# Expert-gate diagonals moved from the Scalar engine to the Vector engine in the PEER accumulation pipeline

A Trainium2 kernel in raw Bass, reviewed for correctness before it was run.

## The reference

~~~python
import jax, jax.numpy as jnp
from jax import lax
import numpy as np
D_MODEL = 1024
BATCH = 1
SEQ = 512
DEPTH = 2
DEC_BATCH = 8
DEC_SEQ = 1
PAST_LEN = 1024
PAGE_SIZE = 128
N_EVEN = (DEPTH + 1) // 2
N_ODD = DEPTH // 2
D_CONV = D_MODEL // 2
CONV_W = 3
N_HEADS_B = 8
HEAD_DIM_B = (D_MODEL // 2) // N_HEADS_B
D_ATT = N_HEADS_B * HEAD_DIM_B
DILATED_PAIRS = ((128, 1), (512, 4), (2048, 16))
WINDOW_MAX = max(w for w, _ in DILATED_PAIRS)
ATT_BLOCK = 128
NEG_INF = -1e30
POOL_WINDOWS = (2, 4, 8, 16)
POOL_GROUP = D_MODEL // len(POOL_WINDOWS)
POOL_STATE = max(POOL_WINDOWS) - 1
PEER_HEADS = 8
PEER_QDIM = 256
PEER_HALF = PEER_QDIM // 2
N_KEYS = 128
N_EXPERTS = N_KEYS * N_KEYS
PEER_TOPK = 16
PEER_CHUNK = 256
NORM_EPS = 1e-6
kernel_name = 'hybrid_conv_dilated_pool_peer_step'
def rms_norm(x, g):
    x32 = x.astype(jnp.float32)
    r = lax.rsqrt(jnp.mean(x32 * x32, axis=-1, keepdims=True) + NORM_EPS)
    return (x32 * r).astype(x.dtype) * g
def split_projection(h, w_in):
    p = h @ w_in
    cuts = [D_CONV, 2 * D_CONV, 3 * D_CONV, 3 * D_CONV + D_ATT, 3 * D_CONV + 2 * D_ATT]
    return jnp.split(p, cuts, axis=-1)
def gated_short_conv(gate_b, u_hist, conv_w):
    T = gate_b.shape[1]
    y = conv_w[0] * u_hist[:, 0:T]
    for i in range(1, CONV_W):
        y = y + conv_w[i] * u_hist[:, i:i + T]
    return gate_b * y
def to_heads(t):
    return t.reshape(t.shape[0], t.shape[1], N_HEADS_B, HEAD_DIM_B)
def dilated_branch_prompt(q, k, v, window, dil):
    b, S, H, hd = q.shape
    n_back = window // dil
    L = S // dil
    nb = -(-L // ATT_BLOCK)
    pad_end = nb * ATT_BLOCK - L
    def residues(t):
        return t.reshape(b, L, dil, H, hd).transpose(0, 2, 1, 3, 4).reshape(b * dil, L, H, hd)
    qb = jnp.pad(residues(q), ((0, 0), (0, pad_end), (0, 0), (0, 0))).reshape(b * dil, nb, ATT_BLOCK, H, hd)
    def band(t):
        tb = jnp.pad(residues(t), ((0, 0), (ATT_BLOCK, pad_end), (0, 0), (0, 0)))
        tb = tb.reshape(b * dil, nb + 1, ATT_BLOCK, H, hd)
        return jnp.concatenate([tb[:, :-1], tb[:, 1:]], axis=2)
    kb, vb = band(k), band(v)
    s = jnp.einsum('bnqhd,bnkhd->bnhqk', qb, kb)
    qi = jnp.arange(ATT_BLOCK)[:, None]
    ki = jnp.arange(2 * ATT_BLOCK)[None, :]
    dist = qi + ATT_BLOCK - ki
    key_pos = (jnp.arange(nb) * ATT_BLOCK - ATT_BLOCK)[:, None, None] + ki[None]
    mask = ((dist >= 0) & (dist <= n_back))[None] & (key_pos >= 0)
    s = jnp.where(mask[None, :, None], s, NEG_INF)
    m = jnp.max(s, axis=-1, keepdims=True)
    p = jnp.exp(s - m)
    den = jnp.sum(p, axis=-1)
    o = jnp.einsum('bnhqk,bnkhd->bnqhd', p, vb) / den.transpose(0, 1, 3, 2)[..., None]
    lse = (m[..., 0] + jnp.log(den)).transpose(0, 1, 3, 2)
    o = o.reshape(b * dil, nb * ATT_BLOCK, H, hd)[:, :L]
    lse = lse.reshape(b * dil, nb * ATT_BLOCK, H)[:, :L]
    o = o.reshape(b, dil, L, H, hd).transpose(0, 2, 1, 3, 4).reshape(b, S, H, hd)
    lse = lse.reshape(b, dil, L, H).transpose(0, 2, 1, 3).reshape(b, S, H)
    return o, lse
def dilated_branch_sample(q, k_all, v_all, window, dil, wb):
    T = q.shape[1]
    n_back = window // dil
    idx = wb + jnp.arange(T)[:, None] - jnp.arange(n_back + 1)[None, :] * dil
    valid = idx >= 0
    idx = jnp.maximum(idx, 0)
    kg = k_all[:, idx]
    vg = v_all[:, idx]
    s = jnp.einsum('bthd,btjhd->bhtj', q, kg)
    s = jnp.where(valid[None, None], s, NEG_INF)
    m = jnp.max(s, axis=-1, keepdims=True)
    p = jnp.exp(s - m)
    den = jnp.sum(p, axis=-1)
    o = jnp.einsum('bhtj,btjhd->bthd', p, vg) / den.transpose(0, 2, 1)[..., None]
    lse = (m[..., 0] + jnp.log(den)).transpose(0, 2, 1)
    return o, lse
def combine_branches(branches):
    o = jnp.stack([br[0] for br in branches])
    lse = jnp.stack([br[1] for br in branches])
    wts = jax.nn.softmax(lse, axis=0)
    return jnp.sum(wts[..., None] * o, axis=0)
def even_mixer_prompt(h, w_in, conv_w, w_out):
    b, S, _ = h.shape
    gate_b, gate_c, xv, q, k, v = split_projection(h, w_in)
    u_hist = jnp.pad(gate_c * xv, ((0, 0), (CONV_W - 1, 0), (0, 0)))
    y_a = gated_short_conv(gate_b, u_hist, conv_w)
    q, k, v = to_heads(q), to_heads(k), to_heads(v)
    qf = q.astype(jnp.float32) * HEAD_DIM_B ** -0.5
    kf, vf = k.astype(jnp.float32), v.astype(jnp.float32)
    y_b = combine_branches([dilated_branch_prompt(qf, kf, vf, w, d) for w, d in DILATED_PAIRS])
    y_b = y_b.reshape(b, S, D_ATT).astype(h.dtype)
    out = jnp.concatenate([y_a, y_b], axis=-1) @ w_out
    wb = min(WINDOW_MAX, S)
    return out, u_hist[:, -(CONV_W - 1):], k[:, S - wb:], v[:, S - wb:]
def even_mixer_sample(h, conv_state, k_state, v_state, w_in, conv_w, w_out):
    b, T, _ = h.shape
    gate_b, gate_c, xv, q, k, v = split_projection(h, w_in)
    u_hist = jnp.concatenate([conv_state.astype(h.dtype), gate_c * xv], axis=1)
    y_a = gated_short_conv(gate_b, u_hist, conv_w)
    q, k, v = to_heads(q), to_heads(k), to_heads(v)
    wb = k_state.shape[1]
    k_all = jnp.concatenate([k_state.astype(h.dtype), k], axis=1)
    v_all = jnp.concatenate([v_state.astype(h.dtype), v], axis=1)
    qf = q.astype(jnp.float32) * HEAD_DIM_B ** -0.5
    kf, vf = k_all.astype(jnp.float32), v_all.astype(jnp.float32)
    y_b = combine_branches([dilated_branch_sample(qf, kf, vf, w, d, wb) for w, d in DILATED_PAIRS])
    y_b = y_b.reshape(b, T, D_ATT).astype(h.dtype)
    out = jnp.concatenate([y_a, y_b], axis=-1) @ w_out
    return out, u_hist[:, -(CONV_W - 1):], k_all[:, -wb:], v_all[:, -wb:]
def pool_mix(u, pool_w, pool_b, pool_scale, n_out):
    b, L, _ = u.shape
    u32 = u.astype(jnp.float32)
    csum = jnp.concatenate([jnp.zeros_like(u32[:, :1]), jnp.cumsum(u32, axis=1)], axis=1)
    rows = jnp.arange(1, L + 1, dtype=jnp.float32)
    groups = []
    for g, w in enumerate(POOL_WINDOWS):
        c = csum[:, :, g * POOL_GROUP:(g + 1) * POOL_GROUP]
        lagged = jnp.pad(c[:, :L + 1 - w], ((0, 0), (w - 1, 0), (0, 0)))
        mean = (c[:, 1:] - lagged) / jnp.minimum(rows, w)[None, :, None]
        groups.append(mean - u32[:, :, g * POOL_GROUP:(g + 1) * POOL_GROUP])
    y = jnp.stack(groups, axis=2)[:, L - n_out:].astype(u.dtype)
    y = jnp.einsum('btgc,gcd->btgd', y, pool_w) + pool_b
    return y.reshape(b, n_out, D_MODEL) * pool_scale
def peer_ffn(h, wq, subkeys, u_tab, v_tab):
    b, T, D = h.shape
    n = b * T
    chunk = min(PEER_CHUNK, n)
    n_chunks = -(-n // chunk)
    hc = jnp.pad(h.reshape(n, D), ((0, n_chunks * chunk - n), (0, 0))).reshape(n_chunks, chunk, D)
    sk = subkeys.astype(jnp.float32)
    def retrieve(hb):
        q = (hb @ wq).astype(jnp.float32).reshape(chunk, PEER_HEADS, 2, PEER_HALF)
        s = jnp.einsum('nhcd,hckd->nhck', q, sk)
        sv, si = lax.top_k(s, PEER_TOPK)
        cand = (sv[:, :, 0, :, None] + sv[:, :, 1, None, :]).reshape(chunk, PEER_HEADS, PEER_TOPK * PEER_TOPK)
        cs, ci = lax.top_k(cand, PEER_TOPK)
        i1 = jnp.take_along_axis(si[:, :, 0], ci // PEER_TOPK, axis=-1)
        i2 = jnp.take_along_axis(si[:, :, 1], ci % PEER_TOPK, axis=-1)
        expert = i1 * N_KEYS + i2
        g = jax.nn.softmax(cs, axis=-1)
        act = jax.nn.gelu(jnp.einsum('nd,nhkd->nhk', hb, u_tab[expert]).astype(jnp.float32), approximate=False)
        return jnp.einsum('nhk,nhkd->nd', (g * act).astype(hb.dtype), v_tab[expert])
    out = lax.map(retrieve, hc)
    return out.reshape(n_chunks * chunk, D)[:n].reshape(b, T, D)
def setup_inputs(seed: int = 0) -> dict:
    key = jax.random.key(seed)
    ks = jax.random.split(key, 20)
    f32 = jnp.float32
    wb = min(WINDOW_MAX, PAST_LEN)
    def nrm(k, shape, scale):
        return jax.random.normal(k, shape, f32) * scale
    return {
        'x_prompt': nrm(ks[0], (BATCH, SEQ, D_MODEL), 1.0),
        'x_sample': nrm(ks[1], (DEC_BATCH, DEC_SEQ, D_MODEL), 1.0),
        'state_conv': nrm(ks[2], (N_EVEN, DEC_BATCH, CONV_W - 1, D_CONV), 1.0),
        'state_win_k': nrm(ks[3], (N_EVEN, DEC_BATCH, wb, N_HEADS_B, HEAD_DIM_B), 1.0),
        'state_win_v': nrm(ks[4], (N_EVEN, DEC_BATCH, wb, N_HEADS_B, HEAD_DIM_B), 1.0),
        'state_pool': nrm(ks[5], (N_ODD, DEC_BATCH, POOL_STATE, D_MODEL), 1.0),
        'norm_mix': 1.0 + nrm(ks[6], (DEPTH, D_MODEL), 0.1),
        'w_in_ab': nrm(ks[7], (N_EVEN, D_MODEL, 3 * D_CONV + 3 * D_ATT), D_MODEL ** -0.5),
        'conv_w': nrm(ks[8], (N_EVEN, CONV_W, D_CONV), 0.5),
        'w_out_ab': nrm(ks[9], (N_EVEN, D_CONV + D_ATT, D_MODEL), (D_CONV + D_ATT) ** -0.5),
        'pool_w': nrm(ks[10], (N_ODD, len(POOL_WINDOWS), POOL_GROUP, POOL_GROUP), POOL_GROUP ** -0.5),
        'pool_b': nrm(ks[11], (N_ODD, len(POOL_WINDOWS), POOL_GROUP), 0.01),
        'pool_scale': 1.0 + nrm(ks[12], (N_ODD, D_MODEL), 0.1),
        'norm_ffn': 1.0 + nrm(ks[13], (DEPTH, D_MODEL), 0.1),
        'peer_wq': nrm(ks[14], (DEPTH, D_MODEL, PEER_HEADS * PEER_QDIM), D_MODEL ** -0.5),
        'peer_subkeys': nrm(ks[15], (DEPTH, PEER_HEADS, 2, N_KEYS, PEER_HALF), PEER_HALF ** -0.5),
        'peer_u': nrm(ks[16], (DEPTH, N_EXPERTS, D_MODEL), D_MODEL ** -0.5),
        'peer_v': nrm(ks[17], (DEPTH, N_EXPERTS, D_MODEL), 0.2),
        'norm_final': 1.0 + nrm(ks[18], (D_MODEL,), 0.1),
    }
def reference(x_prompt, x_sample, state_conv, state_win_k, state_win_v, state_pool,
              norm_mix, w_in_ab, conv_w, w_out_ab, pool_w, pool_b, pool_scale,
              norm_ffn, peer_wq, peer_subkeys, peer_u, peer_v, norm_final):
    xp, xs = x_prompt, x_sample
    conv_p, conv_s, wk_p, wk_s, wv_p, wv_s, pool_p, pool_s = [], [], [], [], [], [], [], []
    for l in range(DEPTH):
        hp = rms_norm(xp, norm_mix[l])
        hs = rms_norm(xs, norm_mix[l])
        if l % 2 == 0:
            e = l // 2
            op, cp, kp, vp = even_mixer_prompt(hp, w_in_ab[e], conv_w[e], w_out_ab[e])
            osm, cs, ksm, vsm = even_mixer_sample(hs, state_conv[e], state_win_k[e], state_win_v[e],
                                                  w_in_ab[e], conv_w[e], w_out_ab[e])
            conv_p.append(cp); conv_s.append(cs)
            wk_p.append(kp); wk_s.append(ksm)
            wv_p.append(vp); wv_s.append(vsm)
        else:
            o = l // 2
            op = pool_mix(hp, pool_w[o], pool_b[o], pool_scale[o], hp.shape[1])
            pool_p.append(hp[:, -POOL_STATE:])
            hcat = jnp.concatenate([state_pool[o].astype(hs.dtype), hs], axis=1)
            osm = pool_mix(hcat, pool_w[o], pool_b[o], pool_scale[o], hs.shape[1])
            pool_s.append(hcat[:, -POOL_STATE:])
        xp = xp + op
        xs = xs + osm
        xp = xp + peer_ffn(rms_norm(xp, norm_ffn[l]), peer_wq[l], peer_subkeys[l], peer_u[l], peer_v[l])
        xs = xs + peer_ffn(rms_norm(xs, norm_ffn[l]), peer_wq[l], peer_subkeys[l], peer_u[l], peer_v[l])
    y_prompt = rms_norm(xp, norm_final)
    y_sample = rms_norm(xs, norm_final)
    return (y_prompt, y_sample, jnp.stack(conv_p), jnp.stack(conv_s), jnp.stack(wk_p), jnp.stack(wk_s),
            jnp.stack(wv_p), jnp.stack(wv_s), jnp.stack(pool_p), jnp.stack(pool_s))
_drawn_inputs = setup_inputs
def setup_inputs(seed=0):
    import zlib
    import numpy as np
    out = dict(_drawn_inputs(seed))
    spreads = {}
    factors = {'pool_b': 6.141}
    for name, (base, spread) in spreads.items():
        noise = np.random.default_rng([zlib.crc32(name.encode()), seed]).standard_normal(out[name].shape)
        drawn = base * np.exp(spread * noise) if base else spread * noise
        out[name] = __import__('jax').numpy.asarray(drawn.astype(out[name].dtype))
    for name, factor in factors.items():
        out[name] = (out[name] * factor).astype(out[name].dtype)
    return out
~~~

## The kernel before

This version passed the check below.

Parts that the change does not touch are left out, as marked.

~~~python
import concourse.bass as bass
from concourse import mybir
from concourse.alu_op_type import AluOpType as ALU
from contextlib import ExitStack
import math
f32 = mybir.dt.float32
u32 = mybir.dt.uint32
i32 = mybir.dt.int32
ACT = mybir.ActivationFunctionType
AX = mybir.AxisListType
P = 128
D = 1024
KD = D // P
SEQ = 512
T = SEQ // P
B = 8
L = 2
NH = 8
HD = 64
DA = NH * HD
CA = DA // P
PAST = 1024
PH = 8
HC = 2 * PH
NK = 128
NE = NK * NK
TOP = 16
EPS = 1e-6
NEG = -1e30
LOWEST = -3.0e38
POOL_W = (2, 4, 8, 16)
NG = len(POOL_W)
GW = D // NG
PS = max(POOL_W) - 1
WC = P
NW = 3
BT = T // 2
BN = BT * P
HT_N = BN + B
NB = 5
ACC_BANKS = (6, 4)
SLOTS = 7
ROW = 2 * D
DVE_LAG = 3
ADD_AT = 3
LEAD = 6
DIAGS = 4
SETS = 4
PAIRS = TOP // 2
LOW = PH * B
SAMPLE_ROWS = 65
LOC = (P, P, SAMPLE_ROWS)
TASKS = T * PH + 1
NORMS = ((1, 2, 0), (1, 2, 0), (3, 4), (3, 4), (1, 2), (1, 2), (3, 4, 0), (3, 4, 0), (1,), (2,), (3,), (4,), (0,))
FINAL = 8
# ... lines 56 to 156 left out
EARLY = 4
# ... lines 158 to 161 left out
AHEAD = TOP // 2
HALF = TOP // 2
def searched_at(task):
    return (task - 1) * TOP - AHEAD
def agenda():
    found = {}
    def spread(todo, start, end):
        scale = (end - start) / sum(n for _, n in todo)
        at = float(start)
        for piece, n in todo:
            found.setdefault(math.floor(at), []).append(piece)
            at += n * scale
    spread(opening()[1], -LEAD, 2.5 * TOP)
    for l, b, start, queries, end in ((0, 1, 2.5 * TOP, 12.8 * TOP, 19.8 * TOP), (1, 0, 20 * TOP, 28 * TOP, 33.8 * TOP),
# ... lines 176 to 186 left out
AGENDA = agenda()
# ... lines 188 to 194 left out
CLOSING = closing()
def is_sample(tau):
    return tau % TASKS == T * PH
def steps(tau):
    return PAIRS if is_sample(tau) else TOP
def first(tau):
    return tau * TOP - tau // TASKS * (TOP - PAIRS)
def places(tau, k):
    n = TOP // steps(tau)
    return range(k * n, (k + 1) * n)
def jobs_of(piece):
# ... lines 206 to 243 left out
def build(nc, x_prompt, x_sample, state_conv, state_win_k, state_win_v, state_pool, norm_mix, w_in_ab,
# ... lines 245 to 247 left out
    JOBS = psum_jobs()
    ctx = ExitStack()
    with ctx:
        def sb(name, shape, dt=f32):
            return ctx.enter_context(nc.sbuf_tensor(name, shape, dt))
        def sem(name):
            return ctx.enter_context(nc.semaphore(name))
        X = sb("X", [P, T + 1, D])
        H = sb("H", [P, (T + 1) * D])
        Hv = H[:, :].rearrange("p (s d) -> p s d", d=D)
        HT = sb("HT", [P, KD, HT_N])
        SC = sb("SC", [P, T * HC * NK + 2 * NK])
        RING = sb("RING", [P, SLOTS * ROW])
        WCH = sb("WCH", [P, NW, KD, WC])
        KT = sb("KT", [P, CA, SEQ])
        VN = sb("VN", [P, T, DA])
        YT = sb("YT", [P, KD, HT_N])
        SKT = sb("SKT", [P, HC, NK])
        G = sb("G", [P, D])
        ident = sb("ident", [P, P])
        COUNT = sb("COUNT", [P, T, P])
        MASKED = sb("MASKED", [P, T, P])
        POOL_CUR = sb("POOL_CUR", [P, NG, P])
        POOL_PREV = sb("POOL_PREV", [P, NG, P])
        POOL_FIRST = sb("POOL_FIRST", [P, NG, P])
        POOL_STATE_M = sb("POOL_STATE_M", [P, NG, B])
        POOL_NEW_M = sb("POOL_NEW_M", [P, NG, B])
        diag = sb("diag", [P, DIAGS, P])
        sel_b = sb("sel_b", [P, B])
        pidx = sb("pidx", [P, PAIRS], u32)
        pex = sb("pex", [P, PAIRS])
        ones = sb("ones", [P, 1])
        convw = sb("convw", [P, 3, CA])
        u_last = sb("u_last", [P, CA, 2])
        pT_s = sb("pT_s", [P, KD, B])
        ss = sb("ss", [P, T + 1])
        rstd = sb("rstd", [P, T + 1])
        negm = sb("negm", [P, 2])
        den = sb("den", [P, 2, NH])
        rden = sb("rden", [P, 2, NH])
        snegm, sden, srden = (sb(name, [P, 1]) for name in ("snegm", "sden", "srden"))
        iota16 = sb("iota16", [P, TOP])
        W = sb("W", [P, 4 * 2 * NK])
        scw = W[:, 2 * NK:4 * NK].rearrange("p (c k) -> p c k", c=2)
        cand = W[:, 4 * NK:6 * NK]
        candw = W[:, 6 * NK:8 * NK]
        onehot = sb("onehot", [P, 2, TOP, TOP])
        sv = sb("sv", [P, 2, TOP])
        si = sb("si", [P, 2, TOP], u32)
        sif = sb("sif", [P, 2, TOP])
        ci = sb("ci", [P, TOP], u32)
        cij = sb("cij", [P, 2, TOP], u32)
        cijf = sb("cijf", [P, 2, TOP])
        picked = sb("picked", [P, 2, TOP])
        cs = sb("cs", [P, SETS, TOP])
        ncs = sb("ncs", [P, SETS])
        idx = sb("idx", [P, SETS, TOP], u32)
        ex = sb("ex", [P, SETS, TOP])
        exsum = sb("exsum", [P, SETS])
        rsum = sb("rsum", [P, 2])
        dots = sb("dots", [P, SETS, TOP])
        act_h = sb("act_h", [P, SETS, TOP])
        gate = sb("gate", [P, SETS, TOP])
        rows = RING[:, :].rearrange("p (s n) -> p s n", n=ROW)
        hrep = (H[:, BT * D + D:BT * D + 2 * D], KT[:, :, :].rearrange("p c n -> p (c n)")[:, 0:D])
        KV = 3 * DA
        kv = RING[:, 0:2 * KV].rearrange("p (a t n) -> p a t n", a=2, t=3)
        prod = RING[:, 2 * KV:3 * KV]
        masked = (RING[:, 3 * KV:3 * KV + DA], prod[:, 0:DA])
        o = 3 * KV + DA
        sk_nat0 = RING[:, o:o + HC * P].rearrange("p (h d) -> p h d", h=HC)
        o += HC * P
        q_s, k_s, v_s, unew = (RING[:, o + n * DA:o + (n + 1) * DA] for n in range(4))
        o += 4 * DA
        conv_rows = RING[0:3 * CA, o:o + P]
        conv_st_rows = RING[0:2 * B, o + P:o + P + DA]
        o += P + DA
        c_s, u_s, qT_s, kT_s = (RING[:, o + n * CA * B:o + (n + 1) * CA * B].rearrange("p (c b) -> p c b", c=CA)
                                for n in range(4))
        o += 4 * CA * B
        conv_st = RING[:, o:o + 2 * CA * B].rearrange("p (c b j) -> p c b j", c=CA, b=B)
        UW = BN + 2
        o = BT * HC * NK
        uT = SC[:, o:o + CA * UW].rearrange("p (c n) -> p c n", c=CA)
        o += CA * UW
        qT = SC[:, o:o + CA * BN].rearrange("p (c n) -> p c n", c=CA)
        o += CA * BN
        Y = SC[:, o:o + 2 * DA].rearrange("p (a n) -> p a n", a=2)
        S = H[:, 3 * D:4 * D].rearrange("p (a n) -> p a n", a=2)
        PT = H[:, 4 * D:5 * D].rearrange("p (a n) -> p a n", a=2)
        utail = S[:, 0, :]
        YTf = YT[:, :, :].rearrange("p k n -> p (k n)")
# ... lines 340 to 356 left out
        POOL_STEPS = 8 + 5 * NG
# ... lines 358 to 360 left out
        SP_ = SC[:, o:o + 2 * P + SAMPLE_ROWS]
        o += 2 * P + SAMPLE_ROWS
        SPT = SC[:, o:o + 3 * B * NH].rearrange("p (t n) -> p t n", t=3)
        assert o + 3 * B * NH <= T * HC * NK
        CHUNKS = chunk_list()
        PSUM = ctx.enter_context(nc.psum_tensor("PSUM", [P, 8, 512], f32))
# ... lines 367 to 382 left out
        pool_stored = sem("pool_stored")
        kstage_stored = [sem(f"kstage_stored{n}") for n in range(2)]
        cache_copied = [sem(f"cache_copied{n}") for n in range(2)]
        pool_consts = sem("pool_consts")
        consts = sem("consts")
        dve_chain = sem("dve_chain")
        squares_ready = sem("squares_ready")
        root_ready = sem("root_ready")
        rows_normed = sem("rows_normed")
        kv_cleared = sem("kv_cleared")
        max_ready = sem("max_ready")
        exp_ready = sem("exp_ready")
        probs_ready = sem("probs_ready")
        y_done = sem("y_done")
        y_normed = sem("y_normed")
        k_scored = sem("k_scored")
        sy_done = sem("sy_done")
        sy_moved = sem("sy_moved")
        sprobs_ready = sem("sprobs_ready")
        smax_ready = sem("smax_ready")
        sexp_ready = sem("sexp_ready")
        landed = [sem(f"landed{s}") for s in range(SLOTS)]
        ring_cleared = sem("ring_cleared")
        prev_saved = sem("prev_saved")
        dot_done = sem("dot_done")
        v_freed = sem("v_freed")
        idx_ready = sem("idx_ready")
        cs_ready = sem("cs_ready")
        gates_exp = sem("gates_exp")
        act_chain = sem("act_chain")
        weights_ready = sem("weights_ready")
        diag_ready = sem("diag_ready")
        acc_added = sem("acc_added")
        def bank(name):
            return PSUM[:, JOBS[name][0], :]
        def wait_full(eng, name):
            b, use = JOBS[name]
            eng.wait_ge(bank_full[b], use + 1)
        def emptied(ins, name):
            ins.then_inc(bank_emptied[JOBS[name][0]], 1)
        def wait_emptied(eng, name):
            b, use = JOBS[name]
            eng.wait_ge(bank_emptied[b], use + 1)
        def task(l, i, h):
            return l * TASKS + i * PH + h
        def sample_task(l):
            return l * TASKS + T * PH
        def unit(l, n):
            return l * (T + 1) + n
        def accumulator(n):
            return ACC_BANKS[0 if n < BT or n % 2 else 1]
        def rows_by(e, n=None):
            return sum(len(slots) for slots in NORMS[:e]) + (len(NORMS[e]) if n is None else n)
        def wait_chunk(eng, piece):
            n = CHUNKS.index(piece)
            eng.wait_ge(w_loaded[n % NW], 16 * (n // NW + 1))
            return WCH[:, n % NW, :, :]
        block = ctx.enter_context(nc.Block())
        @block.sync
        def _(sp):
# ... lines 443 to 477 left out
            def front(piece):
# ... lines 479 to 520 left out
                if piece == ("q", 1, 0, 4):
                    sp.wait_ge(dot_done, first(task(0, BT + 1, 0)))
                    spread_sample(0)
                if piece == ("squares", 4):
# ... lines 525 to 572 left out
        def _(pool):
            made = [0]
            def step(ins):
                made[0] += 1
                ins.then_inc(pool_consts, 1)
                pool.wait_ge(pool_consts, made[0])
            def keep(ap, base, cm, pattern, fill=0.0, op=ALU.is_ge):
                step(nc.gpsimd.affine_select(out=ap, in_=ap, compare_op=op, fill=fill, base=base,
                                             pattern=pattern, channel_multiplier=cm))
            step(nc.gpsimd.memset(ident[:], 0.0))
            keep(ident[:], 0, 1, [[-1, P]], fill=1.0, op=ALU.not_equal)
            step(nc.gpsimd.iota(dist, pattern=[[-P, T], [-1, P]], base=(T - 1) * P, channel_multiplier=1,
                                allow_small_or_imprecise_dtypes=True))
# ... lines 586 to 611 left out
            def gather(tau, k):
                use = first(tau) + k
                if use >= SLOTS:
                    pool.wait_ge(v_freed, use - SLOTS + 1)
                at = pidx[:, k:k + 1] if is_sample(tau) else idx[:, tau % SETS, k:k + 1]
                pool.indirect_dma_start(
                    rows[:, use % SLOTS, :], None, peer_uv.rearrange("l e n -> (l e) n"),
                    bass.IndirectOffsetOnAxis(ap=at, axis=0),
                ).then_inc(landed[use % SLOTS], 16)
            pool.wait_ge(ring_cleared, 1)
            for tau in range(L * TASKS):
                pool.wait_ge(idx_ready, tau + 1)
                for k in range(steps(tau)):
                    gather(tau, k)
        @block.tensor
        def _(pe):
            opened = []
            def open_bank(name):
                b, use = JOBS[name]
                assert use == sum(JOBS[other][0] == b for other in opened), name
                opened.append(name)
                if use:
                    pe.wait_ge(bank_emptied[b], use)
                return PSUM[:, b, :]
            def close_bank(ins, name):
                ins.then_inc(bank_full[JOBS[name][0]], 1)
            def transposes(name, width, pieces):
                out = open_bank(name)
                for n, src in enumerate(pieces):
                    rows, cols = src.shape
                    last = nc.tensor.transpose(out[0:cols, n * width:n * width + rows], src, ident[0:rows, 0:rows])
                close_bank(last, name)
            def chunks(row, n=4):
# ... lines 645 to 707 left out
            def sample_weights():
                pe.wait_ge(k_scored, B)
                out = open_bank(("ssT",))
                for c in range(3):
                    last = nc.tensor.transpose(out[0:B * NH, c * P:(c + 1) * P],
                                               S_all[:, c, :, :].rearrange("p b h -> p (b h)"), ident[:])
                close_bank(last, ("ssT",))
                pe.wait_ge(sprobs_ready, 1)
                out = open_bank(("spT",))
                for c in range(3):
                    last = nc.tensor.transpose(out[0:LOC[c], c * B * NH:(c + 1) * B * NH],
                                               SP_[0:B * NH, c * P:c * P + LOC[c]], ident[0:B * NH, 0:B * NH])
                close_bank(last, ("spT",))
            def sample_output(b):
# ... lines 722 to 731 left out
            def pooled(b, j, half):
# ... lines 733 to 735 left out
                for c in range(4):
                    ch = 4 * half + c
                    g = ch * P // GW
                    cols = slice(ch * P, (ch + 1) * P)
                    o_ = out[:, c * P:(c + 1) * P]
                    last = nc.tensor.matmul(o_, Hv[:, t + 1, cols], (POOL_CUR if t else POOL_FIRST)[:, g, :],
# ... lines 742 to 873 left out
            def accumulate(n, tau, k, out_n, opens, closes):
                use = first(tau) + k
                pe.wait_ge(diag_ready, use + 1)
                for half in range(2):
                    last = nc.tensor.matmul(PSUM[0:out_n, accumulator(n) + half, :], diag[:, use % DIAGS, 0:out_n],
                                            rows[:, use % SLOTS, D + half * 512:D + half * 512 + 512],
                                            start=opens and k == 0, stop=closes and k == steps(tau) - 1,
                                            skip_group_check=True)
                last.then_inc(v_freed, 1)
            def wait_accumulator(n):
                if n == BT:
# ... lines 885 to 888 left out
            def front_at(tau, k):
                for place in places(tau, k):
                    for piece in AGENDA.get(tau * TOP + place, ()):
                        front(piece)
# ... lines 893 to 913 left out
        def _(act):
            def copy_out(name, out, src, scale=1.0):
                wait_full(act, name)
                emptied(nc.scalar.activation(out, src, ACT.Copy, scale=scale), name)
            def wide(name, n=4, width=P):
                return bank(name)[:, 0:n * width].rearrange("p (c n) -> p c n", c=n)
            def two_tiles(piece, n=P):
                return bank(piece)[:, 0:BT * n].rearrange("p (t n) -> p t n", t=BT)
            def attend(b, m):
                n = BT * NH
                if m >= 1:
                    w = (b * BT + (m - 1) // NH + 1) * P
                    if m >= 3:
                        act.wait_ge(y_done, b * n + m - 2)
                    copy_out(("pT", b, m - 1), PT[:, (m - 1) % 2, 0:w], bank(("pT", b, m - 1))[:, 0:w])
                if (m >= 2 and (m - 2) % NH == NH - 1) or m == n:
                    j = (m - 2) // NH
                    copy_out(("yT", b, j), YT[:, CA:2 * CA, j * P:(j + 1) * P], wide(("yT", b, j)))
            def exponentials(b, m):
                w = (b * BT + m // NH + 1) * P
                act.wait_ge(max_ready, b * BT * NH + m + 1)
                nc.scalar.activation(S[:, m % 2, 0:w], S[:, m % 2, 0:w], ACT.Exp,
                                     bias=negm[:, m % 2:m % 2 + 1]).then_inc(exp_ready, 1)
            def front(piece):
                kind = piece[0]
                if kind == "squares":
                    act.wait_ge(squares_ready, piece[1] + 1)
                    nc.scalar.activation(rstd[:], ss[:], ACT.Sqrt).then_inc(root_ready, 1)
                if kind == "hT":
# ... lines 943 to 949 left out
                if kind == "p" and piece[2] in "cqk":
                    b, k, c = piece[1:]
                    big, small, scale = {"c": (uT[:, c, 2:UW], c_s, 1.0), "q": (qT[:, c, :], qT_s, HD ** -0.5),
                                         "k": (KT[:, c, b * BN:(b + 1) * BN], kT_s, 1.0)}[k]
                    wait_full(act, piece)
                    last = nc.scalar.activation(big, bank(piece)[:, 0:BN], ACT.Copy, scale=scale)
                    if b == 0:
                        last = nc.scalar.activation(small[:, c, :], bank(piece)[:, BN:HT_N], ACT.Copy, scale=scale)
                    emptied(last, piece)
                if kind == "v":
                    b, c = piece[1:]
                    cols = slice(c * P, (c + 1) * P)
                    wait_full(act, piece)
                    last = nc.scalar.activation(VN[:, b * BT:(b + 1) * BT, cols], two_tiles(piece), ACT.Copy)
                    if b == 0:
                        last = nc.scalar.activation(v_s[0:B, cols], bank(piece)[0:B, BN:BN + P], ACT.Copy)
                    emptied(last, piece)
                if kind == "wo":
# ... lines 968 to 973 left out
                    copy_out(("kns",), k_s[0:B, :], bank(("kns",))[0:B, :])
                    copy_out(("qns",), q_s[0:B, :], bank(("qns",))[0:B, :])
                if piece == ("tails", 0):
                    copy_out(("us",), unew[0:B, :], bank(("us",))[0:B, :])
                if piece == ("tails", 1):
                    copy_out(("utail",), utail[0:2, :], bank(("utail",))[0:2, :])
                if kind == "attend":
                    attend(*piece[1:])
                if kind == "exp" and piece[2] < BT * NH:
                    exponentials(*piece[1:])
                if kind == "weights":
                    act.wait_ge(smax_ready, 1)
                    nc.scalar.activation(SP_[0:B * NH, :], bank(("ssT",))[0:B * NH, 0:2 * P + SAMPLE_ROWS], ACT.Exp,
                                         bias=snegm[0:B * NH, 0:1]).then_inc(sexp_ready, 1)
                if kind == "pp":
                    b, j, half = piece[1:]
                    copy_out(piece, pT[b][:, j, 4 * half:4 * half + 4, :], wide(piece))
                if kind == "pps":
                    copy_out(piece, pT_s[:, :, :], wide(piece, KD, B))
                if kind == "q":
                    l, b, hc = piece[1:]
                    if hc >= 2:
                        wait_full(act, ("sc", l, b, hc - 2))
                    w = HT_N if has_sample(l, b) else BN
                    copy_out(piece, qp[:, hc % 2, 0:w], bank(piece)[:, 0:w])
            def gates(par, tau):
                act.wait_ge(cs_ready, tau + 1)
                nc.scalar.activation(ex[:, par, :], cs[:, par, :], ACT.Exp, bias=ncs[:, par:par + 1],
                                     accum_out=exsum[:, par:par + 1]).then_inc(gates_exp, 1)
            chained = [0]
            def chain(ins):
                chained[0] += 1
                ins.then_inc(act_chain, 1)
                act.wait_ge(act_chain, chained[0])
            def diagonal(tau, k):
                use, st = first(tau) + k, tau % SETS
                column = slice(k, k + 1)
                selector, n = (sel_b[:], B) if is_sample(tau) else (ident[:], P)
                weight = pex[:, column] if is_sample(tau) else ex[:, st, column]
                if k == 0:
                    act.wait_ge(weights_ready, tau + 1)
                act.wait_ge(dot_done, use + 1)
                chain(nc.scalar.activation(act_h[:, st, column], dots[:, st, column], ACT.Gelu))
                chain(nc.scalar.activation(gate[:, st, column], act_h[:, st, column], ACT.Copy, scale=weight))
                if use >= DIAGS:
                    act.wait_ge(v_freed, use - DIAGS + 1)
                nc.scalar.activation(diag[:, use % DIAGS, 0:n], selector, ACT.Copy,
                                     scale=gate[:, st, column]).then_inc(diag_ready, 1)
            def between(tau, place):
                if place == 2 and tau + 1 < L * TASKS:
                    gates((tau + 1) % SETS, tau + 1)
                for piece in CLOSING.get((tau, place), ()):
                    front(piece)
                for piece in AGENDA.get(tau * TOP + place - 1, ()):
                    front(piece)
            for piece in opening()[0]:
                front(piece)
            gates(0, 0)
            for at in range(-LEAD, -1):
                for piece in AGENDA.get(at, ()):
                    front(piece)
            for tau in range(L * TASKS):
                for k in range(steps(tau)):
                    diagonal(tau, k)
                    for place in places(tau, k):
                        between(tau, place)
            front(("squares", FINAL + T))
        @block.vector
        def _(dve):
            chain = {"n": 0}
            def step(ins):
                chain["n"] += 1
                ins.then_inc(dve_chain, 1)
                dve.wait_ge(dve_chain, chain["n"])
            V = nc.vector
            def squares(e):
                for s in NORMS[e]:
                    n = P if s else B
                    chain["n"] += 1
                    V.tensor_tensor_reduce(out=Hv[0:n, s, :], in0=X[0:n, s, :], in1=X[0:n, s, :], scale=1.0,
                                           scalar=0.0, op0=ALU.mult, op1=ALU.add,
                                           accum_out=ss[0:n, s:s + 1]).then_inc(dve_chain, 1)
                dve.wait_ge(dve_chain, chain["n"])
                V.tensor_scalar(ss[:], ss[:], 1.0 / D, EPS, ALU.mult, ALU.add).then_inc(squares_ready, 1)
            def normed_rows(e):
                dve.wait_ge(root_ready, e + 1)
                step(V.reciprocal(rstd[:], rstd[:]))
                dve.wait_ge(g_loaded, 16 * (min(e, FINAL) + 1))
                for s in NORMS[e]:
                    n = P if s else B
                    V.scalar_tensor_tensor(out=Hv[0:n, s, :], in0=X[0:n, s, :], scalar=rstd[0:n, s:s + 1],
                                           in1=G[0:n, :], op0=ALU.mult, op1=ALU.mult).then_inc(rows_normed, 1)
            V.memset(X[:, 0, :], 0.0).then_inc(consts, 1)
# ... lines 1067 to 1082 left out
            step(V.tensor_scalar(MASKED[:], COUNT[:], 0.0, NEG, ALU.is_equal, ALU.mult))
            step(V.tensor_reduce(sel_b[:], ident[:].rearrange("p (h b) -> p b h", b=B),
                                 AX.X, ALU.add))
            step(V.memset(rden[:], 0.0))
            V.memset(den[:], 0.0).then_inc(consts, 1)
            def pool_matrices():
                dve.wait_ge(pool_consts, POOL_STEPS)
                for g, w in enumerate(POOL_W):
                    step(V.tensor_scalar(window, tplus1, float(w), None, ALU.min))
                    step(V.reciprocal(window, window))
                    step(V.tensor_tensor(POOL_FIRST[:, g, :], POOL_CUR[:, g, :], window, ALU.mult))
                    step(V.tensor_tensor(POOL_FIRST[:, g, :], POOL_FIRST[:, g, :], ident[:], ALU.subtract))
                    step(V.tensor_scalar(POOL_CUR[:, g, :], POOL_CUR[:, g, :], 1.0 / w, None, ALU.mult))
                    step(V.tensor_tensor(POOL_CUR[:, g, :], POOL_CUR[:, g, :], ident[:], ALU.subtract))
                    step(V.tensor_scalar(POOL_PREV[:, g, :], POOL_PREV[:, g, :], 1.0 / w, None, ALU.mult))
                    step(V.tensor_scalar(POOL_STATE_M[:, g, :], POOL_STATE_M[:, g, :], 1.0 / w, None, ALU.mult))
                    step(V.tensor_scalar(POOL_NEW_M[:, g, :], ident[:, 0:B], 1.0 / w - 1.0, None, ALU.mult))
                step(V.tensor_copy(sel[0:B, :, :], ident[0:B, 0:B].unsqueeze(2).to_broadcast([B, B, P])))
                V.memset(negm[:], 0.0).then_inc(consts, 1)
                dve.wait_ge(consts, 3)
# ... lines 1103 to 1162 left out
            def counted(b, m):
# ... lines 1164 to 1167 left out
                V.tensor_tensor_reduce(out=S[:, m % 2, 0:n], in0=S[:, m % 2, 0:n],
                                       in1=COUNT[:, T - 1 - t:T, :].rearrange("p a b -> p (a b)"), scale=1.0, scalar=0.0,
                                       op0=ALU.mult, op1=ALU.add, accum_out=den[:, t % 2, h:h + 1]).then_inc(probs_ready, 1)
            def attention_normed(t):
# ... lines 1172 to 1193 left out
            def sample_weights():
                R = B * NH
                NS = 2 * P + SAMPLE_ROWS
# ... lines 1197 to 1206 left out
                for c in range(3):
                    ins = V.tensor_copy(SPT[0:LOC[c], c, :], bank(("spT",))[0:LOC[c], c * R:(c + 1) * R])
                    if c < 2:
                        step(ins)
                emptied(ins, ("spT",))
            def sample_output(b):
                wait_full(dve, ("so", b))
                if b >= 2:
                    dve.wait_ge(sy_done, b - 1)
                emptied(V.tensor_tensor(masked[b % 2][0:NH, :].rearrange("p (h d) -> p h d", h=NH),
                                        bank(("so", b))[0:NH, :].rearrange("p (h d) -> p h d", h=NH),
                                        ident[0:NH, 0:NH].unsqueeze(2).to_broadcast([NH, NH, HD]), ALU.mult), ("so", b))
            def sample_gathered():
                dve.wait_ge(sy_done, B)
# ... lines 1221 to 1231 left out
            def pool_added(b, j, half):
                piece = ("pl", b, j, half)
                s, n = (b * BT + j + 1, P) if j < BT else (0, B)
                cols = slice(half * 512, (half + 1) * 512)
                out = bank(piece)[0:n, :]
                wait_full(dve, piece)
# ... lines 1238 to 1253 left out
            def front(piece):
# ... lines 1255 to 1295 left out
                if kind == "sc":
                    key_scores(*piece[1:])
            def search(part, src, st, offset, paired):
                sums = cand.rearrange("p (a b) -> p a b", a=TOP)
                sc = src.rearrange("p (c k) -> p c k", c=2)
# ... lines 1301 to 1318 left out
                if part == 6:
                    step(V.max(cs[:, st, 0:8], cand))
                    step(V.max_index(ci[:, 0:8], cs[:, st, 0:8], cand))
                if part == 7:
                    step(V.match_replace(candw, cs[:, st, 0:8], cand, LOWEST))
                    step(V.max(cs[:, st, 8:16], candw))
                if part == 8:
                    V.tensor_scalar(ncs[:, st:st + 1], cs[:, st, 0:1], -1.0, None, ALU.mult).then_inc(cs_ready, 1)
                    step(V.max_index(ci[:, 8:16], cs[:, st, 8:16], candw))
                if part == 9:
                    step(V.tensor_scalar(cij[:, 0, :], ci[:], 4, None, ALU.logical_shift_right))
# ... lines 1330 to 1336 left out
                    step(V.tensor_tensor(onehot[:], onehot[:], sif[:].unsqueeze(2).to_broadcast([P, 2, TOP, TOP]), ALU.mult))
                if part == 12:
                    step(V.tensor_reduce(picked[:], onehot[:], AX.X, ALU.add))
                    step(V.tensor_scalar(picked[:, 0, :], picked[:, 0, :], float(NK), float(offset), ALU.mult, ALU.add))
                if part == 13 and paired:
                    V.tensor_tensor(pidx[0:LOW, :], pairs(picked[:, 0, :], True), pairs(picked[:, 1, :], True), ALU.add)
                    V.tensor_tensor(pidx[LOW:P, :], pairs(picked[:, 0, :], False), pairs(picked[:, 1, :], False),
                                    ALU.add).then_inc(idx_ready, 1)
                elif part == 13:
                    V.tensor_tensor(idx[:, st, :], picked[:, 0, :], picked[:, 1, :], ALU.add).then_inc(idx_ready, 1)
            def product(tau, row, k):
                use = first(tau) + k
                u = rows[:, use % SLOTS, 0:D]
                dve.wait_ge(landed[use % SLOTS], 16 * (use // SLOTS + 1))
                V.tensor_tensor_reduce(out=u, in0=u, in1=row, scale=1.0, scalar=0.0, op0=ALU.mult, op1=ALU.add,
                                       accum_out=dots[:, tau % SETS, k:k + 1]).then_inc(dot_done, 1)
            def pairs(ap, low):
                return ap.rearrange("p (j two) -> p j two", two=2)[0:LOW, :, 0] if low else \
                    ap.rearrange("p (j two) -> p j two", two=2)[LOW:P, :, 1]
            def weigh(tau):
                st = tau % SETS
                total = rsum[:, tau % 2:tau % 2 + 1]
                dve.wait_ge(gates_exp, tau + 1)
                step(V.reciprocal(total, exsum[:, st:st + 1]))
                if is_sample(tau):
                    V.tensor_scalar(pex[0:LOW, :], pairs(ex[:, st, :], True), total[0:LOW, :], None, ALU.mult)
                    last = V.tensor_scalar(pex[LOW:P, :], pairs(ex[:, st, :], False), total[LOW:P, :], None, ALU.mult)
                else:
                    last = V.tensor_scalar(ex[:, st, :], ex[:, st, :], total, None, ALU.mult)
                last.then_inc(weights_ready, 1)
            Xf = X[:, :, :].rearrange("p s d -> p (s d)")
            def add_unit(n):
                l, i = divmod(n, T + 1)
                tau, at, m = (sample_task(l), 0, B) if i == T else (task(l, i, PH - 1), (i + 1) * D, P)
                dve.wait_ge(v_freed, first(tau) + steps(tau))
                for half in range(2):
                    out = Xf[0:m, at + half * 512:at + half * 512 + 512]
                    last = V.tensor_tensor(out, PSUM[0:m, accumulator(n) + half, :], out, ALU.add)
                last.then_inc(acc_added, 1)
            NT = 2 * NK
            def search_step(at):
                n, part = divmod(at, TOP)
                l, place = divmod(n, TASKS)
                if n >= L * TASKS:
                    return
                if part == 0:
                    if place == T * PH:
                        sample_placed(l)
                    elif place % (BT * PH) < PH:
                        h = place % PH
                        wait_emptied(dve, ("sc", l, place // (BT * PH), 2 * h))
                        wait_emptied(dve, ("sc", l, place // (BT * PH), 2 * h + 1))
                search(part, SC[:, place * NT:(place + 1) * NT], n % SETS, l * NE, place == T * PH)
            def between(tau, k):
                l, place = divmod(tau, TASKS)
                if k == ADD_AT and tau and place % PH == 0:
                    add_unit(unit(l, place // PH) - 1)
                if k == 10 and tau + 1 < L * TASKS:
                    weigh(tau + 1)
                search_step((tau + 1) * TOP + k + AHEAD)
                for piece in AGENDA.get(tau * TOP + k - DVE_LAG, ()):
                    front(piece)
                for piece in CLOSING.get((tau, k), ()):
                    front(piece)
            dve.wait_ge(x_loaded, 16 * (BT + 1))
            for piece in opening()[0]:
                front(piece)
                if piece == ("sc", 0, 0, 1):
                    for j in range(4):
                        wait_emptied(dve, ("skT", 0, j))
                    dve.wait_ge(own_stored, 48)
                    dve.sem_inc(ring_cleared, 1)
                if piece[0:3] == ("sc", 0, 0) and piece[3] >= 1:
                    for at in range(6 * (piece[3] - 1), 6 * piece[3] if piece[3] + 1 < EARLY else TOP):
                        search_step(at)
            for at in range(TOP, TOP + AHEAD):
                search_step(at)
            weigh(0)
            for at in range(-LEAD, -DVE_LAG):
                for piece in AGENDA.get(at, ()):
                    front(piece)
            for l in range(L):
                for i in range(T):
                    for h in range(PH):
                        for k in range(TOP):
                            product(task(l, i, h), Hv[:, i + 1, :], k)
                            between(task(l, i, h), k)
                tau = sample_task(l)
                dve.wait_ge(hrep_moved, 32 * PH * (l + 1))
                for k in range(PAIRS):
                    product(tau, hrep[l], k)
                    for place in places(tau, k):
                        between(tau, place)
            add_unit(unit(1, T))
# ... lines 1431 to 1433 left out
_INS = ["x_prompt", "x_sample", "state_conv", "state_win_k", "state_win_v", "state_pool", "norm_mix", "w_in_ab",
        "conv_w", "w_out_ab", "pool_w", "pool_b", "pool_scale", "norm_ffn", "peer_wq", "peer_subkeys", "peer_uv",
        "norm_final"]
_OUTS = [("y_prompt", (1, SEQ, D)), ("y_sample", (B, 1, D)), ("conv_prompt", (1, 1, 2, DA)),
# ... lines 1438 to 1440 left out
def kernel(**inputs):
# ... lines 1442 to 1446 left out
    for name in _INS:
# ... lines 1448 to 1460 left out
        args.append(nc.dram_tensor(f"in_{name}", a.shape, mybir.dt.from_np(a.dtype), kind="ExternalInput").ap())
    for name, shape in _OUTS:
        args.append(nc.dram_tensor(f"out_{name}", shape, f32, kind="ExternalOutput").ap())
# ... lines 1464 to 1472 left out
~~~

## The change

The change takes two of the three small Scalar-engine operations off each expert step. ScalarE now runs only the Gelu on the dot product and raises `gelu_done`. VectorE then builds the gated diagonal for the accumulate matmul in one `tensor_scalar`, multiplying the selector by the activation and by the softmax weight. The `gate` buffer and the `act_chain` and `weights_ready` semaphores go away, the last because the softmax weights are now produced and consumed on the same engine.

~~~diff
--- before.py
+++ after.py
@@ -306,9 +306,8 @@
         exsum = sb("exsum", [P, SETS])
         rsum = sb("rsum", [P, 2])
         dots = sb("dots", [P, SETS, TOP])
         act_h = sb("act_h", [P, SETS, TOP])
-        gate = sb("gate", [P, SETS, TOP])
         rows = RING[:, :].rearrange("p (s n) -> p s n", n=ROW)
         hrep = (H[:, BT * D + D:BT * D + 2 * D], KT[:, :, :].rearrange("p c n -> p (c n)")[:, 0:D])
         KV = 3 * DA
         kv = RING[:, 0:2 * KV].rearrange("p (a t n) -> p a t n", a=2, t=3)
@@ -408,10 +407,9 @@
         v_freed = sem("v_freed")
         idx_ready = sem("idx_ready")
         cs_ready = sem("cs_ready")
         gates_exp = sem("gates_exp")
-        act_chain = sem("act_chain")
-        weights_ready = sem("weights_ready")
+        gelu_done = sem("gelu_done")
         diag_ready = sem("diag_ready")
         acc_added = sem("acc_added")
         def bank(name):
             return PSUM[:, JOBS[name][0], :]
@@ -999,27 +997,13 @@
             def gates(par, tau):
                 act.wait_ge(cs_ready, tau + 1)
                 nc.scalar.activation(ex[:, par, :], cs[:, par, :], ACT.Exp, bias=ncs[:, par:par + 1],
                                      accum_out=exsum[:, par:par + 1]).then_inc(gates_exp, 1)
-            chained = [0]
-            def chain(ins):
-                chained[0] += 1
-                ins.then_inc(act_chain, 1)
-                act.wait_ge(act_chain, chained[0])
-            def diagonal(tau, k):
-                use, st = first(tau) + k, tau % SETS
+            def activate(tau, k):
                 column = slice(k, k + 1)
-                selector, n = (sel_b[:], B) if is_sample(tau) else (ident[:], P)
-                weight = pex[:, column] if is_sample(tau) else ex[:, st, column]
-                if k == 0:
-                    act.wait_ge(weights_ready, tau + 1)
-                act.wait_ge(dot_done, use + 1)
-                chain(nc.scalar.activation(act_h[:, st, column], dots[:, st, column], ACT.Gelu))
-                chain(nc.scalar.activation(gate[:, st, column], act_h[:, st, column], ACT.Copy, scale=weight))
-                if use >= DIAGS:
-                    act.wait_ge(v_freed, use - DIAGS + 1)
-                nc.scalar.activation(diag[:, use % DIAGS, 0:n], selector, ACT.Copy,
-                                     scale=gate[:, st, column]).then_inc(diag_ready, 1)
+                act.wait_ge(dot_done, first(tau) + k + 1)
+                nc.scalar.activation(act_h[:, tau % SETS, column], dots[:, tau % SETS, column],
+                                     ACT.Gelu).then_inc(gelu_done, 1)
             def between(tau, place):
                 if place == 2 and tau + 1 < L * TASKS:
                     gates((tau + 1) % SETS, tau + 1)
                 for piece in CLOSING.get((tau, place), ()):
@@ -1033,9 +1017,9 @@
                 for piece in AGENDA.get(at, ()):
                     front(piece)
             for tau in range(L * TASKS):
                 for k in range(steps(tau)):
-                    diagonal(tau, k)
+                    activate(tau, k)
                     for place in places(tau, k):
                         between(tau, place)
             front(("squares", FINAL + T))
         @block.vector
@@ -1362,9 +1346,19 @@
                     V.tensor_scalar(pex[0:LOW, :], pairs(ex[:, st, :], True), total[0:LOW, :], None, ALU.mult)
                     last = V.tensor_scalar(pex[LOW:P, :], pairs(ex[:, st, :], False), total[LOW:P, :], None, ALU.mult)
                 else:
                     last = V.tensor_scalar(ex[:, st, :], ex[:, st, :], total, None, ALU.mult)
-                last.then_inc(weights_ready, 1)
+                step(last)
+            def diagonal(tau, k):
+                use, st = first(tau) + k, tau % SETS
+                column = slice(k, k + 1)
+                selector, n = (sel_b[:], B) if is_sample(tau) else (ident[:], P)
+                weight = pex[:, column] if is_sample(tau) else ex[:, st, column]
+                dve.wait_ge(gelu_done, use + 1)
+                if use >= DIAGS:
+                    dve.wait_ge(v_freed, use - DIAGS + 1)
+                V.tensor_scalar(diag[:, use % DIAGS, 0:n], selector, act_h[:, st, column], weight,
+                                ALU.mult, ALU.mult).then_inc(diag_ready, 1)
             Xf = X[:, :, :].rearrange("p s d -> p (s d)")
             def add_unit(n):
                 l, i = divmod(n, T + 1)
                 tau, at, m = (sample_task(l), 0, B) if i == T else (task(l, i, PH - 1), (i + 1) * D, P)
@@ -1393,8 +1387,10 @@
                     add_unit(unit(l, place // PH) - 1)
                 if k == 10 and tau + 1 < L * TASKS:
                     weigh(tau + 1)
                 search_step((tau + 1) * TOP + k + AHEAD)
+                if k in places(tau, k * steps(tau) // TOP)[-1:]:
+                    diagonal(tau, k * steps(tau) // TOP)
                 for piece in AGENDA.get(tau * TOP + k - DVE_LAG, ()):
                     front(piece)
                 for piece in CLOSING.get((tau, k), ()):
                     front(piece)
~~~

## The check

The check is the build for the chip, then a run in the instruction-level simulator with its race detector on. The run must end, and the outputs must be finite and agree with the reference within bounds. The ways it can end:

A. it passes
B. a data race: two accesses to the same memory (SBUF, PSUM or DRAM) that nothing orders, a PSUM bank conflict among them
C. a semaphore race: a wait that different increments can meet, or an increment or clear that is not ordered with a wait and can change what the wait sees
D. deadlock or hang: instructions wait on each other for ever, whether the build finds the cycle, the simulator stops, or the run times out
E. NaN or inf turns up in an output or on the way
F. wrong values: finite, but they differ from the reference by more than the check allows
G. a read of memory that was never written or still holds another tile's data, or an access out of bounds
H. the build refuses the kernel: no space, an operand or instruction that the hardware rules do not allow, or a check of the builder such as low-precision accumulation
I. the chip stops the program with an error

## The review, before the run

**Cross-engine progress (highest risk).** VectorE used to wait for ScalarE in this loop through `gates_exp`, through front pieces, and indirectly through the seven-slot ring. Now every place contains `dve.wait_ge(gelu_done, use + 1)` for the step just multiplied. VectorE can therefore never run a place ahead of ScalarE's `activate`.

The agenda lags were chosen for a looser coupling. ScalarE runs `AGENDA.get(tau * TOP + place - 1, ())`, so the piece at index a runs after `activate` of place a+1. VectorE runs `AGENDA.get(tau * TOP + k - DVE_LAG, ())` with `DVE_LAG = 3`, so the same piece runs at place a+3, after `diagonal(a+3)`.

A piece in which ScalarE waits for VectorE now closes a cycle. ScalarE's `squares` piece does `act.wait_ge(squares_ready, piece[1] + 1)`. VectorE's `squares(e)` raises that semaphore, most plausibly from the same piece in its elided `front`.

Take a = 40 and count places as uses, as holds before the first sample task:
- ScalarE finishes `activate` at place 41, so `gelu_done` is 42. It then blocks on `squares_ready`.
- VectorE finishes place 41. At place 42 it issues the product and enters `diagonal`, which needs `gelu_done` ≥ 43.
- That Gelu sits behind ScalarE's blocked wait.
- The squares VectorE owes come at place 43, behind its own blocked wait.

Neither engine moves. Before the change, VectorE simply ran on to place 43. The norms between the opening and the final ones have to run through the agenda, so the situation recurs.

The same inequality applies to `exponentials`, which waits on `max_ready`. It also applies to ScalarE copies of banks that PE fills after waiting on VectorE (`pT`, probably `hT`). Each needs its producing VectorE piece at least two indices earlier in the agenda. The `spread` function visible here enforces no such gap.

`CLOSING` is safe, since both engines use the same place and `diagonal` needs only that place's `activate`. The opening lists run outside the loop and are unaffected.

**PE against VectorE.** The wait `v_freed, use - DIAGS + 1` allows VectorE three places beyond PE's last unfinished accumulate. With a lag of 3 this is enough for a PE piece that waits on VectorE. `add_unit` at place 3 needs only diagonals already issued. Safe as far as the shown code goes.

**Increment counts.** `activate` and `diagonal` each run `steps(tau)` times per task. For samples, `k in places(...)[-1:]` picks odd places, so there are eight diagonals. For prompts it is true at every k. `gelu_done` and `diag_ready` both end at 1040.

**Buffers.**
- `act_h`: ScalarE writes it and VectorE reads it after `gelu_done`. Reuse four tasks later is gated by a later `dot_done`. Safe.
- `dots`: VectorE rewrites a column only after its own wait on that column's Gelu. Safe.
- `ex` and `pex`: `step(last)` makes VectorE wait before a diagonal reads them. `gates` overwrites a set only after a much later VectorE increment of `cs_ready`. Safe.
- `diag`: the fourth-previous use is freed by `v_freed`, and PE waits for `diag_ready`. Safe.
- Removed names: the shown code has no remaining user of `gate`, `act_chain` or `weights_ready`.

**Operands and numerics.** Both pointer scalars are fp32 `[P, 1]` in SBUF starting at partition 0. The Trainium skill, "DVE: scalar operands, raw-bit mode, write accounting and state across instructions", requires only that the two share a dtype. Selectors hold 0 or 1, so (1·a)·w equals the old product up to rounding. Nothing new reads unwritten memory.

**Least trusted place.** The `gelu_done` wait inside VectorE's `between`, set against the lag difference of two places on agenda pieces where ScalarE depends on VectorE. The only escape is that the elided VectorE `front` computes squares under an earlier piece and every other such pair is two indices apart.

Chances: A 16, B 3, C 1, D 76, E 1, F 1, G 0, H 2, I 0.

Forecast: D.

## The result

The version deadlocked.

~~~text
DeadlockException: Deadlock detected!
simulate(): machine quiescent with 41 timeline(s) still parked — deadlock:
  core 0 I-11088: parked on SemWait { wait: SyncWait { sync_type: semaphore, id: 136, ant_name: Some("squares_ready"), wait_mode: sem_ge_imm, wait_value: Some(3), wait_reg: None }, receive_overhead_ns: 8 }
  core 0 I-11090: parked on DeviceAcquire { device: Engine { engine: Activation, component: WAIT_STAGE }, role: OTHER, parts: DeviceParts { mask: 65535, mode: 0 } }
  core 0 I-11092: parked on DeviceAcquire { device: Engine { engine: Activation, component: WAIT_STAGE }, role: OTHER, parts: DeviceParts { mask: 65535, mode: 0 } }
  core 0 I-11094: parked on DeviceAcquire { device: Engine { engine: Activation, component: WAIT_STAGE }, role: OTHER, parts: DeviceParts { mask: 65535, mode: 0 } }
  core 0 I-11096: parked on DeviceAcquire { device: Engine { engine: Activation, component: WAIT_STAGE }, role: OTHER, parts: DeviceParts { mask: 65535, mode: 0 } }
  core 0 I-11098: parked on DeviceAcquire { device: Engine { engine: Activation, component: WAIT_STAGE }, role: OTHER, parts: DeviceParts { mask: 65535, mode: 0 } }
  core 0 I-11100: parked on DeviceAcquire { device: Engine { engine: Activation, component: WAIT_STAGE }, role: OTHER, parts: DeviceParts { mask: 65535, mode: 0 } }
  core 0 I-11102: parked on DeviceAcquire { device: Engine { engine: Activation, component: WAIT_STAGE }, role: OTHER, parts: DeviceParts { mask: 65535, mode: 0 } }
  core 0 I-11104: parked on DeviceAcquire { device: Engine { engine: Activation, component: WAIT_STAGE }, role: OTHER, parts: DeviceParts { mask: 65535, mode: 0 } }
  core 0 I-11110: parked on DeviceAcquire { device: Engine { engine: Activation, component: ISSUE_QUEUE }, role: OTHER, parts: DeviceParts { mask: 65535, mode: 0 } }
  core 0 I-14581: parked on SemWait { wait: SyncWait { sync_type: semaphore, id: 165, ant_name: Some("gelu_done"), wait_mode: sem_ge_imm, wait_value: Some(43), wait_reg: None }, receive_overhead_ns: 11 }
  core 0 I-290: parked on SemWait { wait: SyncWait { sync_type: semaphore, id: 138, ant_name: Some("rows_normed"), wait_mode: sem_ge_imm, wait_value: Some(8), wait_reg: None }, receive_overhead_ns: 0 }
  core 0 I-6103: parked on DeviceAcquire { device: Engine { engine: PE, component: WAIT_STAGE }, role: OTHER, parts: DeviceParts { mask: 65535, mode: 0 } }
  core 0 I-6103: parked on SemWait { wait: SyncWait { sync_type: semaphore, id: 166, ant_name: Some("diag_ready"), wait_mode: sem_ge_imm, 
~~~

## The repair

A later version passed the same check. Against the failing version:

~~~diff
--- before.py
+++ after.py
@@ -35,20 +35,21 @@
 WC = P
 NW = 3
 BT = T // 2
 BN = BT * P
 HT_N = BN + B
 NB = 5
 ACC_BANKS = (6, 4)
 SLOTS = 7
 ROW = 2 * D
-DVE_LAG = 3
-ADD_AT = 3
+DVE_LAG = 2
+ACT_LAG = 2
+ADD_AT = 2
 LEAD = 6
 DIAGS = 4
 SETS = 4
 PAIRS = TOP // 2
 LOW = PH * B
 SAMPLE_ROWS = 65
 LOC = (P, P, SAMPLE_ROWS)
 TASKS = T * PH + 1
 NORMS = ((1, 2, 0), (1, 2, 0), (3, 4), (3, 4), (1, 2), (1, 2), (3, 4, 0), (3, 4, 0), (1,), (2,), (3,), (4,), (0,))
@@ -1002,24 +1003,24 @@
                 column = slice(k, k + 1)
                 act.wait_ge(dot_done, first(tau) + k + 1)
                 nc.scalar.activation(act_h[:, tau % SETS, column], dots[:, tau % SETS, column],
                                      ACT.Gelu).then_inc(gelu_done, 1)
             def between(tau, place):
                 if place == 2 and tau + 1 < L * TASKS:
                     gates((tau + 1) % SETS, tau + 1)
                 for piece in CLOSING.get((tau, place), ()):
                     front(piece)
-                for piece in AGENDA.get(tau * TOP + place - 1, ()):
+                for piece in AGENDA.get(tau * TOP + place - ACT_LAG, ()):
                     front(piece)
             for piece in opening()[0]:
                 front(piece)
             gates(0, 0)
-            for at in range(-LEAD, -1):
+            for at in range(-LEAD, -ACT_LAG):
                 for piece in AGENDA.get(at, ()):
                     front(piece)
             for tau in range(L * TASKS):
                 for k in range(steps(tau)):
                     activate(tau, k)
                     for place in places(tau, k):
                         between(tau, place)
             front(("squares", FINAL + T))
         @block.vector
~~~

## Which parts matter

Each of these was run through the same check:

- only the part of the repair at lines 44 to 45 (from `DVE_LAG = 3`) of the failing version: deadlocked, as before
- the repair without its part at lines 1011 to 1011 (from `for piece in AGENDA.get(tau * TOP + place - 1, ()):`) of the failing version: deadlocked, as before
- the repair without its part at lines 1016 to 1016 (from `for at in range(-LEAD, -1):`) of the failing version: failed with a data race ("RaceCondition: Single-core race (core 0) / WRITE(YT) without proper synchronization with prior op WRITE(YT) which is Activation instruction #104, but this WRITE is only synchronized with Activation instructions through #102. / Prior Instruction I-10969 : ACT Activation wait:S[bank_full2]>=25 out=[dt.float32@YT_set:[[2112, 128], [1, 264]]] in=[dt.float32@PSUM_set+1024:[[4096, 128], [1, 264]], 0, 1, 0] func=ActivationFunctionType.Copy  update:S[bank_emptied2]++1")

## Why

The fault is a lag mismatch that the new wait turned into a cycle. ScalarE walks the agenda with `AGENDA.get(tau * TOP + place - 1, ())`, so it reaches index a at place a+1, after that place's `activate`. VectorE uses `AGENDA.get(tau * TOP + k - DVE_LAG, ())` with `DVE_LAG = 3`. It reaches index a at place a+3, after `diagonal` of that place. That `diagonal` now begins with `dve.wait_ge(gelu_done, use + 1)`.

Among the waits in the message, two matter here: `squares_ready` ≥ 3 and `gelu_done` ≥ 43. The first is ScalarE's `act.wait_ge(squares_ready, piece[1] + 1)` with `piece[1]` = 2. The second is `diagonal` for use 42, which is task 2, k = 10.

VectorE passed its wait for 42, so the Gelu of use 41 ran. The Gelu of use 42 did not, so ScalarE's blocked piece lies between them, in the `between` call of place 41. Its index is therefore 32 + 9 − 1 = 40, which is also `2.5 * TOP`, where a new agenda section starts.

In code order:

- ScalarE: `activate(2, 9)`, then `squares` 2 (waits), then `activate(2, 10)`, which gives the 43rd `gelu_done`.
- VectorE: product of place 42, `diagonal(2, 10)` (waits), index 39, product of place 43, `diagonal(2, 11)`, then index 40, where its half of `squares` 2 would raise `squares_ready` to 3.

Each needed increment stands behind the other engine's wait. The dispatch of `squares` in VectorE's `front` is left out, but the parked values fit it. The `rows_normed` ≥ 8 wait equals `rows_by(2)` = 3 + 3 + 2, and PE's `diag_ready` wait needs a diagonal. Both follow from the stall. The old kernel escaped because VectorE had no Gelu wait at places 42 and 43 and simply reached index 40.

Where a `diagonal` waits at every place, as in the prompt tasks, a same-index ScalarE wait on VectorE can be met only if VectorE's lag does not exceed ScalarE's.

The repair sets both lags to 2. At place a+2 VectorE's diagonal needs only that place's Gelu, which ScalarE issues before its own index a. Both engines then run each agenda index at the same place. This cures the cycle; no wait is removed or hidden.

The runs of parts agree:

- The constants alone leave ScalarE at lag 1 and VectorE at lag 2. Index 40 then falls behind `diagonal` of place 42 while the Gelu of use 42 still waits. It deadlocked.
- Everything except the line in ScalarE's `between` leaves the same 1 against 2 and also deadlocked. It also skips index −2 on ScalarE, since the pre-loop range ends at −3 and place 0 runs −1, so this run does not isolate the lags.
- Everything except the pre-loop range gives ScalarE indices −6 to −2 before the loop, and −2 again at place 0. One index is issued twice. The reported race between two Activation writes of `YT` fits that, since the repeat has no fresh bank to wait for. That line does not break the cycle; it keeps each piece single once the lag moves.

`ADD_AT` = 2 shares a hunk with `DVE_LAG` and was not tested apart. It keeps `add_unit` at the place where the task's index 0 now runs. Whether the check needs it is not settled. Other equal lags, such as 1 and 1 or 3 and 3, were not run. Whether other pairs, such as `exponentials`, would also have locked later is not shown.

## On a chip

It would hang on a chip as well, because two engines would each wait on a semaphore whose increment lies later in the other's stream. This rests on the code, on the simulator's stall, and on the Trainium skill's "PSUM — Partial Sum Buffer", which says the ScalarE and VectorE queues are strict FIFO; no chip run is shown.

## The review in hindsight

The forecast of D was right, and the deciding step was comparing the two agenda offsets with the position of `diagonal` inside VectorE's `between`. The review worked index 40 as its example: `gelu_done` at 42, ScalarE blocked on `squares_ready`, VectorE asking for 43. The tool reported 43 and `squares_ready`, and the run of the constants alone, still at 1 against 2, deadlocked too, which agrees that unequal lags are the cause.

One sentence was too broad. "Now every place contains `dve.wait_ge(gelu_done, use + 1)`" holds for prompt tasks only; in a sample task the wait comes at every second place, as the review's own count of eight diagonals says. The stall is in task 2, a prompt task, so this did not affect the argument.

The review could also have named index 40 as likely from the code rather than as an example, since the agenda's second section starts at `2.5 * TOP`.

## What to carry to other kernels

When work moves from one engine to another and a new per-step wait appears, write both engines' instruction orders for one step side by side and include every piece interleaved by a lag or offset. If engine A runs shared piece a at place a+p and engine B at a+q, and B at every place, before its pieces, now waits for A's step of that place, then a wait by A on B's half of the same piece cannot be met unless q ≤ p. That is a condition to check, not a proof of safety. When a lag changes, change the pre-loop range with it, or an index is issued twice, as in the run with the race, or skipped.
